# A change to a kernel

A Trainium2 kernel in raw Bass. Each change is traced through the code before it is run; then its result is given, and at the end why.

## The inputs

From the reference program:

~~~python
D_MODEL = 1024
BATCH = 1
SEQ = 256
DEPTH = 2
N_MIXERS = 2
DIFF_HEAD_DIM = 64
DIFF_HEADS = D_MODEL // (2 * DIFF_HEAD_DIM)
MOBA_HEAD_DIM = 64
MOBA_HEADS = D_MODEL // MOBA_HEAD_DIM
MOBA_BLOCK = 256
MOBA_TOPK = 3
Q_BLOCK = 128
MOBA_Q_CHUNK = 16
D_FF = 2816
N_EXPERTS = 8
TOP_K_EXPERTS = 2
D_EXPERT = 3584
NORM_EPS = 1e-6
SUBLN_EPS = 1e-5
N_DIFF_LAYERS = (DEPTH + 1) // 2
N_MOBA_LAYERS = DEPTH // 2
kernel_name = 'hybrid_diffattn_moba_moe_trunk'
_drawn_inputs = setup_inputs
def setup_inputs(seed: int = 0) -> dict:
    key = jax.random.key(seed)
    ks = jax.random.split(key, 18)
    D = D_MODEL
    nrm = jax.random.normal
    return {
        'x': nrm(ks[0], (BATCH, SEQ, D), jnp.float32),
        'norm_mix': 1.0 + 0.02 * nrm(ks[1], (DEPTH, D), jnp.float32),
        'norm_ffn': 1.0 + 0.02 * nrm(ks[2], (DEPTH, D), jnp.float32),
        'diff_w_qkv': nrm(ks[3], (N_DIFF_LAYERS, D, 3 * D), jnp.float32) * D ** -0.5,
        'diff_w_o': nrm(ks[4], (N_DIFF_LAYERS, D, D), jnp.float32) * D ** -0.5,
        'diff_lambda': 0.1 * nrm(ks[5], (N_DIFF_LAYERS, 4, DIFF_HEAD_DIM), jnp.float32),
        'diff_subln': 1.0 + 0.02 * nrm(ks[6], (N_DIFF_LAYERS, 2 * DIFF_HEAD_DIM), jnp.float32),
        'moba_w_qkv': nrm(ks[7], (N_MOBA_LAYERS, D, 3 * D), jnp.float32) * D ** -0.5,
        'moba_w_o': nrm(ks[8], (N_MOBA_LAYERS, D, D), jnp.float32) * D ** -0.5,
        'ffn_w_gate': nrm(ks[9], (N_DIFF_LAYERS, D, D_FF), jnp.float32) * D ** -0.5,
        'ffn_w_up': nrm(ks[10], (N_DIFF_LAYERS, D, D_FF), jnp.float32) * D ** -0.5,
        'ffn_w_down': nrm(ks[11], (N_DIFF_LAYERS, D_FF, D), jnp.float32) * D_FF ** -0.5,
        'moe_router': nrm(ks[12], (N_MOBA_LAYERS, D, N_EXPERTS), jnp.float32) * D ** -0.5,
        'moe_w_gate': nrm(ks[13], (N_MOBA_LAYERS, N_EXPERTS, D, D_EXPERT), jnp.float32) * D ** -0.5,
        'moe_w_up': nrm(ks[14], (N_MOBA_LAYERS, N_EXPERTS, D, D_EXPERT), jnp.float32) * D ** -0.5,
        'moe_w_down': nrm(ks[15], (N_MOBA_LAYERS, N_EXPERTS, D_EXPERT, D), jnp.float32) * D_EXPERT ** -0.5,
        'final_norm': 1.0 + 0.02 * nrm(ks[16], (D,), jnp.float32),
    }
def setup_inputs(seed=0):
    import zlib
    import numpy as np
    out = dict(_drawn_inputs(seed))
    spreads = {}
    factors = {}
    for name, (base, spread) in spreads.items():
        noise = np.random.default_rng([zlib.crc32(name.encode()), seed]).standard_normal(out[name].shape)
        drawn = base * np.exp(spread * noise) if base else spread * noise
        out[name] = __import__('jax').numpy.asarray(drawn.astype(out[name].dtype))
    for name, factor in factors.items():
        out[name] = (out[name] * factor).astype(out[name].dtype)
    return out
~~~

## The kernel

This version passes the check below. Parts that the changes do not touch are left out, as marked.

~~~python
import math
from contextlib import ExitStack
import numpy as np
import concourse.bass as bass
from concourse import mybir
F32 = mybir.dt.float32
F32R = mybir.dt.float32r
I32 = mybir.dt.int32
U32 = mybir.dt.uint32
ALU = mybir.AluOpType
ACT = mybir.ActivationFunctionType
AX = mybir.AxisListType
P = 128
GROUP = 512
RING = 7
HL = 12
AHEAD = 8
# ... lines 18 to 20 left out
def trunk(nc, x, norm_mix, norm_ffn, diff_w_qkv, diff_w_o, diff_lambda, diff_subln, moba_w_qkv, moba_w_o,
          ffn_w_gate, ffn_w_up, ffn_w_down, moe_router, moe_w_gate, moe_w_up, moe_w_down, final_norm, out):
    _, T, D = x.shape
    TB = T // P
    KD = D // P
    FF = ffn_w_gate.shape[2]
    E, DE = moe_w_gate.shape[1], moe_w_gate.shape[3]
    W = 512
    NF = -(-FF // W)
# ... lines 30 to 44 left out
    QKV = [("qk", 0), ("v", 0), ("qk", 1), ("qk", 2), ("v", 1), ("qk", 3)]
# ... lines 46 to 68 left out
    NS = len(slots)
# ... lines 70 to 72 left out
    NG = first_group[NS]
# ... lines 74 to 99 left out
    MAX_ITEMS = E + 3
# ... lines 101 to 104 left out
    with ExitStack() as ctx:
        def sb(name, shape, dt=F32, stack=ctx):
            return stack.enter_context(nc.sbuf_tensor(name, shape, dt))
        def sem(name):
            return ctx.enter_context(nc.semaphore(name))
        raw = ExitStack()
        ring = [sb(f"ring{r}", [P, SLOT], F32, raw) for r in range(RING)]
        raw.close()
        wlo = [sb(f"wlo{r}", [P, SLOT], F32R) for r in range(RING)]
# ... lines 114 to 120 stand in the diff
        resT = sb("resT", [P, KD, T])
        rowbuf = sb("rowbuf", [P, TB, D])
        rt = sb("rt", [P, KD, E])
        expert_no = sb("expert_no", [P, E])
        ident = sb("ident", [P, P])
        ones = sb("ones", [P, P])
        before = sb("before", [P, P])
        slotno = sb("slotno", [P, P])
        gain_rows = sb("gain_rows", [40, P])
        gain_cols = sb("gain_cols", [P, 40])
        small = sb("small", [P, 16])
        ssq = sb("ssq", [P, 2, TB])
        rstd = sb("rstd", [P, 2, TB])
# ... lines 134 to 165 left out
        ihi = sb("ihi", [P, KD, P], F32R)
        ilo = sb("ilo", [P, KD, P], F32R)
        yhi = sb("yhi", [P, D], F32R)
# ... lines 169 to 174 left out
        rt_parts = sb("rt_parts", [P, KD, 2 * E], F32R)
# ... lines 176 to 179 left out
        logitT = sb("logitT", [2 * E, T])
        count = pickT[:, :].rearrange("p (a t) -> p a t", a=2)
        chosen = sb("chosen", [P, 2, TB, E])
        member = sb("member", [P, TB, E], F32R)
        pos = sb("pos", [P, 3, E])
        over = sb("over", [P, 5 + E])
        over2 = sb("over2", [P, 2 + E])
        over4 = sb("over4", [P, 4 + E])
        over_before = sb("over_before", [P, E])
        far = sb("far", [P, TB, E])
        jump = sb("jump", [P, E])
        key_jump = sb("key_jump", [P, 2, TB])
        jump_base = sb("jump_base", [P, E])
        first_place = sb("first_place", [P, E])
        place = sb("place", [P, TB, E])
        taken = sb("taken", [P, 2, TB, E])
        hit = sb("hit", [P, 3, E])
        key = sb("key", [P, 2, TB])
        pairs = sb("pairs", [P, 2, TB, 2])
        row_of = sb("row_of", [P, 2, TB], U32)
# ... lines 200 to 204 left out
        extra_f = sb("extra_f", [P, 4])
        extra = sb("extra", [P, 4], I32)
        psA = ctx.enter_context(nc.psum_tensor("psA", [P, 2, W], F32))
        psB = ctx.enter_context(nc.psum_tensor("psB", [P, 2, W], F32))
        psY = ctx.enter_context(nc.psum_tensor("psY", [P, 4, W], F32))
        x_rows = nc.dram_tensor("x_rows", [T + 1, D], F32, kind="Internal").ap()
        out_rows_of = nc.dram_tensor("out_rows_of", [(MAX_ITEMS + 1) * P, D], F32, kind="Internal").ap()
# ... lines 212 to 221 left out
        group_used = sem("group_used")
# ... lines 223 to 231 left out
        sq_done = sem("sq_done")
        sq_added = sem("sq_added")
        norm_mm = sem("norm_mm")
        norm_eps = sem("norm_eps")
        norm_set = sem("norm_set")
# ... lines 237 to 268 left out
        block_done = sem("block_done")
        block_added = sem("block_added")
        thi_done = sem("thi_done")
        tlo_done = sem("tlo_done")
        rowT_mm = sem("rowT_mm")
        rows_set = sem("rows_set")
        logit_mm = sem("logit_mm")
        logitT_out = sem("logitT_out")
        count_set = sem("count_set")
        rowhi_done = sem("rowhi_done")
        rowlo_done = sem("rowlo_done")
# ... lines 280 to 285 left out
        place_set = sem("place_set")
        pos_set = sem("pos_set")
        table_set = sem("table_set")
        pick_set = sem("pick_set")
        gather_mm = sem("gather_mm")
# ... lines 291 to 297 stand in the diff
        table_in = sem("table_in")
        token_set = sem("token_set")
        slot_rows_in = sem("slot_rows_in")
        gate_set = sem("gate_set")
        y_out = sem("y_out")
        y_stored = sem("y_stored")
# ... lines 304 to 315 left out
        stored = sem("stored")
        block = ctx.enter_context(nc.Block())
        def repeat(ap, dim, n):
            layout = [list(d) for d in ap.ap]
# ... lines 320 to 325 stand in the diff
            return t[:, :, :].rearrange("p b n -> p (b n)")[:, 0:w * TB]
        def hid_parts(c):
            if c % 2 == 0:
                return hhi, hlo
            return [t[:, :, :].rearrange("p (b a) n -> p b (a n)", a=2) for t in (ihi, ilo)]
        def blocks(t, first, n):
            return t[:, first:first + n, :].rearrange("p k t -> p (k t)")
        def T_part(which, first, n):
            return blocks(hid_parts(first // 4)[which], first % 4, n)
        def f(ap):
            return ap.bitcast(F32)
# ... lines 337 to 363 left out
        def out_row(tb):
            return blocks(resT, tb * KD // TB, KD // TB)
        def n_items(eng):
            eng.wait_ge(table_set, 1)
            return eng.value_load(extra[0:1, 0:1], min_val=0, max_val=3) + E
        def slot_landed(i, j):
            last = max(s for s in range(NS) if s % RING == (NS + j) % RING)
# ... lines 371 to 375 left out
        GAIN_ROW = (0, 2 * KD, KD, 3 * KD)
        NORM_OF = {0: 0, 2: 1, 3: 2}
        ADDED = {2: 0, 3: 4}
        PARTS = [(half, tb) for half in range(2) for tb in range(TB)]
        def turned(b, q):
            if b == 0:
                return psY[:, q, :]
            return psA[:, q, :] if q < 2 else psY[:, q - 2, :]
        def raw_block(b, q):
            return psY[:, q, :] if b == 0 else blocks(resT, 2 * q, 2)
        def four(ps):
            return ps[:, :, :].rearrange("p b (a t) -> p (b a) t", t=T)
        def half_of(t, half):
            return t[:, :, half * W:(half + 1) * W]
# ... lines 390 to 395 stand in the diff
                sp.dma_start(rowbuf[:, tb, :], x[0, tb * P:(tb + 1) * P, :]).then_inc(x_in[tb], 16)
            for s, (src, groups) in enumerate(slots):
                if s == 2:
                    sp.dma_start(lam, diff_lambda[0].partition_broadcast(P)).then_inc(lam_in, 16)
                    sp.dma_start(rt[:, :, :], moe_router[0].rearrange("(k p) e -> p k e", p=P)).then_inc(router_in, 16)
                if s >= RING:
                    sp.wait_ge(group_used, first_group[s - RING + 1])
                dst = ring[s % RING][:, 0:groups * GROUP]
                if s in paired:
                    dst = dst.rearrange("p (k a n) -> p k a n", a=2, n=T)
                    first = 0
                    if s == 0:
                        for j in range(3):
                            ks = slice(2 * j, 2 * j + 2)
                            for a in range(2):
                                sp.dma_start(dst[:, ks, a, :], src[:, ks, a, :]).then_inc(head_in[j], 16)
                        first = 6
                    for a in range(2):
                        sp.dma_start(dst[:, first:, a, :], src[:, first:, a, :]).then_inc(slot_full[s % RING], 16)
                else:
                    dst = dst.rearrange("p (k n) -> p k n", n=src.shape[2])
                    sp.dma_start(dst, src).then_inc(slot_full[s % RING], 16)
            used_past = sp.alloc_register("used_past")
            sp.reg_mov(used_past, NG + GS * (1 - RING))
            def load(r, dst, src):
                sp.wait_ge(group_used, used_past)
                sp.dma_start(dst, src).then_inc(slot_full[r], 16)
                sp.reg_add(used_past, used_past, GS)
            def item(i, e):
                for j, (kind, c) in enumerate(item_slots):
                    r = (NS + j) % RING
                    if kind == "down":
                        src = moe_w_down[0][e, c * W:(c + 1) * W, :].rearrange("(g p) n -> p g n", p=P)
                    else:
                        w = moe_w_gate if kind == "gate" else moe_w_up
                        src = w[0][e, :, c * W:(c + 1) * W].rearrange("(k p) n -> p k n", p=P)
# ... lines 432 to 442 stand in the diff
            r = NS % RING
            load(r, ring[r][:, :].rearrange("p (k n) -> p k n", n=W), cols(moe_w_gate[0], KD, 0, W))
            for tb in range(TB):
                sp.wait_ge(out_rows, tb + 1)
                sp.dma_start(out[0, tb * P:(tb + 1) * P, :], out_row(tb)).then_inc(stored, 16)
            sp.wait_ge(stored, 16 * TB)
        @block.scalar
        def _(act):
            split = [0]
            def split_to(n):
                n = min(-(-n // lo_piece(n)) * lo_piece(n), NG)
                while split[0] < n:
                    m, size = split[0], hi_piece(split[0])
                    s, g = group_of[m]
                    if s == 0 and g < 6:
                        act.wait_ge(head_in[g // 2], 32)
                    elif s == 0 or g == 0:
                        act.wait_ge(slot_full[s % RING], full_at[s])
                    if m >= HL:
                        act.wait_ge(group_used, m + size - HL)
                    nc.scalar.copy(hi_of(m, size), part_of(ring, s, g, size)).then_inc(hi_done, size)
                    split[0] += size
            def squares(b, q):
# ... lines 466 to 469 left out
                if q >= 2:
                    act.wait_ge(sq_added, 4 * NORM_OF[b] + q - 1)
                nc.scalar.activation(sq_next if q else sq_first, blocks(resT, 2 * q, 2), ACT.Square,
                                     scale=D ** -0.5).then_inc(sq_done, 1)
            def normed_hi(b, q):
# ... lines 475 to 478 left out
                for a in range(2):
                    col = GAIN_ROW[NORM_OF[b]] + 2 * q + a
                    ins = nc.scalar.activation(xhi[:, 2 * q + a, :], raw_block(b, q)[:, a * T:(a + 1) * T], ACT.Copy,
                                               scale=gain_cols[:, col:col + 1])
                ins.then_inc(xhi_done, 1)
            def heads_hi(b, first, last):
                for q in range(first, last):
                    bank = turned(b, q)
                    act.wait_ge(turn_done, TURNS[b] + q + 1)
                    if b == 1:
                        ins = nc.scalar.activation(blocks(xhi, 2 * q, 2), bank, ACT.Copy,
                                                   scale=gain_cols[:, 4 * KD:4 * KD + 1])
# ... lines 491 to 493 left out
            def exps(layer, u):
                n = UNITS * layer + u
                keys = (u % TB + 1) * P
                for i in range(2):
                    act.wait_ge(min_done, 2 * n + i + 1)
                    ins = nc.scalar.activation(probs[:, u % 2, i, 0:keys], psY[:, i, 0:keys], ACT.Exp,
                                               scale=-1.0, bias=score_min[:, layer, u, i:i + 1],
                                               accum_out=prob_sum[:, layer, u, i:i + 1])
                ins.then_inc(exp_done, 1)
            def copy_probT(layer, u):
                n = UNITS * layer + u
                blocks = (u % TB + 1) * (1 if layer == 0 else 2)
# ... lines 506 to 524 left out
            def copy_values(layer, idx):
# ... lines 526 to 529 left out
                for tb in range(TB):
                    ins = nc.scalar.activation(val[:, tb, half * W:(half + 1) * W], ps[:, tb, :], ACT.Copy,
                                               scale=rstd_all[:, T + tb:T + tb + 1])
# ... lines 533 to 543 left out
            for layer in range(2):
# ... lines 545 to 596 left out
                for c in range(NF):
# ... lines 598 to 601 left out
                    last = down_slot[c - 1] if 0 < c < NF - 1 else up_slot[c]
# ... lines 603 to 606 left out
                    nc.scalar.copy(flat(hid_parts(c)[0], w), flat(hidT, w)).then_inc(hhi_done, 1)
# ... lines 608 to 615 left out
            nc.scalar.copy(rt_parts[:, :, 0:E], rt[:, :, :]).then_inc(rt_split, 1)
            nc.scalar.copy(ident_r[:, :], ident[:, :])
            nc.scalar.copy(count[:, 0, :], ones[:, :])
            nc.scalar.copy(count[:, 1, :], before[:, :]).then_inc(count_set, 1)
            def item_split(i, first, last):
                for m in range(first, last, 2):
                    j, g = m // GS, m % GS
                    if g == 0:
                        act.wait_ge(slot_full[(NS + j) % RING], slot_landed(i, j))
# ... lines 625 to 634 stand in the diff
                act.wait_ge(m_hidT, i * NE + (c + 1))
# ... lines 636 to 691 stand in the diff
                    stop = GS * (item_slot["gate", c] + 1) + AHEAD
                    item_split(i, done, stop)
                    done = stop
                    if c:
                        hidden_hi(i, c - 1)
                    act.wait_ge(group_used, used_at(i, stop - AHEAD))
                    nc.scalar.activation(hid, psA[:, 0, :], ACT.Silu).then_inc(m_silu, 1)
# ... lines 699 to 707 left out
            for half in range(2):
                act.wait_ge(group_used, used_at(n, 4 * half - 4))
                nc.scalar.activation(yhi[:, half * W:(half + 1) * W], psY[:, half, :], ACT.Copy,
                                     scale=gate_of_slot[:, 0:1]).then_inc(yhi_done, 1)
# ... lines 712 to 718 left out
        def _(pool):
            links = [0]
            def link(ins):
                links[0] += 1
                ins.then_inc(chain_pool, 1)
                pool.wait_ge(chain_pool, links[0])
# ... lines 725 to 751 left out
            def root(norm, at):
                pool.wait_ge(norm_eps, norm + 1)
                nc.gpsimd.tensor_tensor(at, at, halfneg[:, 0:TB], ALU.pow).then_inc(norm_set, 1)
# ... lines 755 to 769 left out
            nc.gpsimd.memset(f(yhi[:, :]), 0.0).then_inc(zero_set, 1)
            pool.wait_ge(zero_set, 1)
            pool.dma_start(x_rows[T:T + 1, :], f(yhi[0:1, :])).then_inc(scratch_set, 16)
            pool.dma_start(table_of.rearrange("(p b) c -> p (b c)", p=P),
                           table[:, :, :].rearrange("p b c -> p (b c)")).then_inc(scratch_set, 16)
# ... lines 775 to 777 left out
            nc.gpsimd.tensor_scalar(first_place[:, :], expert_no[:, :], float(P), None, ALU.mult)
            nc.gpsimd.tensor_scalar(jump_base[:, :], expert_no[:, :], -float(P), float(P * (E - 1)), ALU.mult,
                                    ALU.add).then_inc(scales_set, 1)
            root(3, rstd[:, 0, :])
            tt = nc.gpsimd.tensor_tensor
            pool.wait_ge(pos_set, 1)
            link(nc.gpsimd.tensor_scalar(over[:, 5:5 + E], pos[:, 2, :], float(P), None, ALU.is_gt))
# ... lines 785 to 791 stand in the diff
            link(tt(hit[:, :, :], hit[:, :, :], repeat(over[:, 5:5 + E], 1, 3), ALU.mult))
            link(tt(hit[:, :, :], hit[:, :, :], repeat(expert_no[:, :], 1, 3), ALU.mult))
# ... lines 794 to 808 stand in the diff
                                                 pairs[:, a, tb, :], None).then_inc(pairs_out, 16)
            pool.wait_ge(pairs_out, 16 * 4)
            pool.dma_start(table[:, :, :], table_of.rearrange("(b p) c -> p b c", p=P)).then_inc(table_in, 16)
            pool.wait_ge(table_in, 16)
            n = n_items(pool)
            with pool.Fori(0, n) as i:
                pool.wait_ge(y_out, i + 1)
                nc.gpsimd.tensor_copy(gate_of_slot[:, :], table[:, bass.ds(i + 1, 1), 1]).then_inc(gate_set, 1)
                pool.wait_ge(gather_mm, 2 * i + 2)
                nc.gpsimd.tensor_copy(token_of[:, :], table[:, bass.ds(i + 2, 1), 0]).then_inc(token_set, 1)
                pool.wait_ge(table_in, 16)
                pool.wait_ge(token_set, i + 1)
                nc.gpsimd.indirect_dma_start(slot_rows[:, :], None, x_rows[:, :],
                                             bass.IndirectOffsetOnAxis(token_of[:, 0:1], 0)).then_inc(slot_rows_in, 16)
            nc.gpsimd.tensor_copy(last_token[:, 0:1], table[:, bass.ds(n, 1), 0])
            link(nc.gpsimd.tensor_copy(last_token[:, 1:2], table[:, bass.ds(n, 1), 0]))
            pool.wait_ge(y_stored, 16 * (n + 1))
# ... lines 826 to 829 left out
            for a in range(2):
                if a:
                    pool.wait_ge(back_in, 16 * TB)
                for tb in range(TB):
                    nc.gpsimd.indirect_dma_start(rowbuf[:, tb, :], None, out_rows_of[:, :],
                                                 bass.IndirectOffsetOnAxis(row_of[:, a, tb:tb + 1], 0),
                                                 compute_op=ALU.add).then_inc(back_in, 16)
# ... lines 837 to 844 left out
        def _(dve):
            links = [0]
            def link(ins):
                links[0] += 1
                ins.then_inc(chain_dve, 1)
                dve.wait_ge(chain_dve, links[0])
# ... lines 851 to 860 left out
            def normed_lo(b, q):
                dve.wait_ge(xhi_done, 4 * b + q + 1)
                for a in range(2):
                    k, col = 2 * q + a, GAIN_ROW[NORM_OF[b]] + 2 * q + a
# ... lines 865 to 868 left out
            def heads_lo(b, first, last):
                for q in range(first, last):
                    bank = turned(b, q)
# ... lines 872 to 879 left out
            def add_block(bank, q, signal, n=1):
                r = blocks(resT, 2 * q, 2)
                nc.vector.tensor_tensor(r, bank, r, ALU.add).then_inc(signal, n)
            def add_squares(norm, q, part):
                dve.wait_ge(sq_done, 4 * norm + q + 1)
                if q >= 2:
                    dve.wait_ge(sq_added, 4 * norm + q - 1)
                nc.vector.tensor_tensor(sq_first, sq_first, part, ALU.add).then_inc(sq_added, 1)
# ... lines 888 to 892 left out
            def norm_column(norm):
                dve.wait_ge(norm_mm, norm + 1)
                if norm < 3:
                    dst, src = rstd_all[:, T:T + TB], psY[:, 3, T:T + TB]
# ... lines 897 to 978 left out
            for layer in range(2):
# ... lines 980 to 1060 left out
                for c in range(NF):
# ... lines 1062 to 1077 left out
                    last = down_slot[c - 1] if 0 < c < NF - 1 else up_slot[c]
# ... lines 1079 to 1091 left out
            def item_halve(i, first, last, step=4):
                for m in range(first, last, step):
                    j, g = m // GS, m % GS
                    dve.wait_ge(hi_done, used_at(i, m + step))
                    nc.vector.tensor_tensor(item_part(wlo, j, g, step), item_part(ring, j, g, step),
                                            f(hi_of(NG + m, step)), ALU.subtract).then_inc(lo_done, step)
            def raw_lo(first, n):
                dve.wait_ge(thi_done, first + n)
                nc.vector.tensor_tensor(T_part(1, first, n), blocks(resT, first, n), f(T_part(0, first, n)),
                                        ALU.subtract).then_inc(tlo_done, n)
            def rows_lo(half):
                dve.wait_ge(rowhi_done, half + 1)
                for tb in range(TB):
                    ins = nc.vector.scalar_tensor_tensor(
                        out=half_rows(xlo, half)[:, tb, :], in0=rowbuf[:, tb, half * W:(half + 1) * W],
                        scalar=rstd[:, 0, tb:tb + 1], in1=f(half_rows(xhi, half)[:, tb, :]), op0=ALU.mult, op1=ALU.subtract)
                ins.then_inc(rowlo_done, 1)
            halve_to(NG)
# ... lines 1110 to 1133 stand in the diff
            dve.wait_ge(logit_half, 1)
            link(nc.vector.tensor_tensor(logit[:, :, :], pair[:, :, 1, :], logit[:, :, :], ALU.add))
            for tb in range(TB):
                ins = nc.vector.max(top[:, tb, :], logit[:, tb, :])
# ... lines 1138 to 1144 left out
            nc.vector.tensor_tensor(member[:, :, :], chosen[:, 0, :, :], chosen[:, 1, :, :], ALU.add).then_inc(member_set, 1)
# ... lines 1146 to 1148 left out
            nc.vector.tensor_tensor(place[:, :, :], psA[:, 0, 0:TB * E].rearrange("p (b e) -> p b e", e=E),
                                    repeat(first_place[:, :], 1, TB), ALU.add).then_inc(place_set, 1)
            dve.wait_ge(place_set, 1)
            link(nc.vector.tensor_tensor(taken[:, :, :, :], chosen[:, :, :, :], repeat(place[:, :, :], 1, 2), ALU.mult))
            link(nc.vector.tensor_reduce(out=key[:, :, :], in_=taken[:, :, :, :], axis=AX.X, op=ALU.add))
            def first_one_hots():
                for tb in range(TB):
                    ins = nc.vector.tensor_scalar(eqA[:, tb, :], slotno[:, :], key[:, 0, tb:tb + 1], None, ALU.is_equal)
                ins.then_inc(pick_set, 1)
            def one_hots():
                dve.wait_ge(pick_set, 1)
                for tb in range(TB):
                    ins = nc.vector.scalar_tensor_tensor(
                        out=pick[:, tb, :], in0=slotno[:, :], scalar=key[:, 1, tb:tb + 1], in1=eqA[:, tb, :],
# ... lines 1163 to 1173 stand in the diff
                nc.vector.tensor_tensor(hlo[:, :, place_of(c)], psB[:, 1, :].rearrange("p (b t) -> p b t", t=P),
                                        f(hhi[:, :, place_of(c)]), ALU.subtract).then_inc(m_hlo, 1)
            first_one_hots()
# ... lines 1177 to 1201 stand in the diff
                done = AHEAD
                for c in range(NE):
                    stop = GS * (item_slot["gate", c] + 1) + AHEAD
                    item_halve(i, done, stop)
                    if c:
                        hidden_lo(i, c - 1)
                    done, stop = stop, GS * (item_slot["up", c] + 1) + AHEAD
# ... lines 1209 to 1211 left out
                    dve.wait_ge(group_used, used_at(i, stop - AHEAD))
                    nc.vector.tensor_tensor(hid, psB[:, 0, :], hid, ALU.mult).then_inc(m_hid, 1)
# ... lines 1214 to 1221 left out
            for half in range(2):
                ws = slice(half * W, (half + 1) * W)
                dve.wait_ge(yhi_done, half + 1)
                nc.vector.scalar_tensor_tensor(out=ylo[:, ws], in0=psY[:, half, :], scalar=gate_of_slot[:, 0:1],
                                               in1=f(yhi[:, ws]), op0=ALU.mult, op1=ALU.subtract).then_inc(ylo_done, 1)
            dve.wait_ge(back_in, 16 * 2 * TB)
            for part, (half, tb) in enumerate(PARTS):
                dve.wait_ge(scatter_mm, part + 1)
                ps, r = psA[:, half, :] if tb else psY[:, 2 + half, :], rowbuf[:, tb, half * W:(half + 1) * W]
                nc.vector.tensor_tensor(r, ps, r, ALU.add).then_inc(add_done, 1)
# ... lines 1232 to 1237 left out
        def _(pe):
            mm = nc.tensor.matmul
# ... lines 1240 to 1290 left out
            def qkv_group(layer, idx, g):
                kind, j = QKV[idx]
                if g == 0 and idx >= 2:
                    last, at = QKV[idx - 2]
# ... lines 1295 to 1362 left out
            def weigh_values(layer, u):
# ... lines 1364 to 1369 left out
                wide = P // heads
                for i in range(heads):
                    for kb in range(tb + 1):
                        c = pair * P + i * wide
# ... lines 1374 to 1382 stand in the diff
            nc.tensor.transpose(psA[:, 0, 0:4 * KD + 1], gain_rows[0:4 * KD + 1, :],
                                ident[0:4 * KD + 1, 0:4 * KD + 1]).then_inc(gains_T, 1)
            pe.wait_ge(consts, 1)
            for tb in range(TB):
                pe.wait_ge(x_in[tb], 16)
                for k in range(KD):
                    ins = nc.tensor.transpose(psY[:, k // 2, k % 2 * T + tb * P:k % 2 * T + (tb + 1) * P],
# ... lines 1390 to 1457 left out
            ins.then_inc(block_done, 1)
            for fb in range(4):
                for n in (end - 5, end - 2, end - 1):
                    ins = last_block(n, fb, n == end - 1)
                if fb == 1:
                    ins.then_inc(block_done, 1)
                if fb == 3:
                    ins.then_inc(group_used, 5)
            def turn_rows(half, tb):
                for k in range(4 * half, 4 * half + 4):
# ... lines 1468 to 1495 stand in the diff
            mm(psA[:, 0, E:2 * E], count[:, 1, :], member[:, 1, :], start=True, stop=False)
# ... lines 1497 to 1509 stand in the diff
                if part:
                    ins.then_inc(gather_mm, 1)
            def turn_slots(i, q):
                pe.wait_ge(slot_rows_in, 16 * i)
                for k in range(4 * q, 4 * q + 4):
                    ins = nc.tensor.transpose(psY[:, 2 + q, (k % 4) * P:(k % 4 + 1) * P], slot_rows[:, k * P:(k + 1) * P],
                                              ident[:, :])
                ins.then_inc(gather_mm, 1)
# ... lines 1518 to 1522 left out
            def item_slot_products(i, j):
# ... lines 1524 to 1530 left out
                for g in range(GS):
# ... lines 1532 to 1540 left out
                    if j == 0:
                        pe.wait_ge(ilo_done, KD * i + (g + 1))
                    if kind == "down":
                        half, k = divmod(g, FBW) if j == IS - 1 else (g % 2, g // 2)
                        ins = three(psY[:, half, :], hhi[:, k, place_of(c)], hlo[:, k, place_of(c)], wh, wl,
                                    c == 0 and k == 0, c == NE - 1 and k == FBW - 1)
                    else:
# ... lines 1548 to 1561 stand in the diff
                    item_slot_products(i, j)
                    if kind == "gate" and c:
                        hidden_turn(i, c - 1)
            pe.wait_ge(ilo_done, KD * n + KD)
# ... lines 1566 to 1587 left out
~~~

## The check

Each version is built for the chip and then run in the instruction-level simulator with its race detector on. The run must end, and the outputs must be finite and agree with the reference within bounds. A version can fail by a data race, a semaphore race, a deadlock, NaN or inf, wrong values, a read of memory that it has not written, or a refusal by the build. The simulator fills memory that was never written with NaN and refuses most reads of bytes that still belong to an earlier tile.

## Change 1, to the kernel above

~~~diff
--- before.py
+++ after.py
@@ -114,7 +114,6 @@
         whi = sb("whi", [P, HL, GROUP], F32R)
         items = ExitStack()
         slot_rows = sb("slot_rows", [P, D], F32, items)
-        y_rows = sb("y_rows", [P, D], F32, items)
         items.close()
         xhi = sb("xhi", [P, KD, T], F32R)
         xlo = sb("xlo", [P, KD, T], F32R)
@@ -291,7 +290,6 @@
         ihi_done = sem("ihi_done")
         ilo_done = sem("ilo_done")
         zero_set = sem("zero_set")
-        xn_set = sem("xn_set")
         scratch_set = sem("scratch_set")
         pairs_set = sem("pairs_set")
         pairs_out = sem("pairs_out")
@@ -320,6 +318,8 @@
             return bass.AP(ap.tensor, ap.offset, layout[:dim] + [[0, n]] + layout[dim:])
         def half_rows(t, half):
             return t[:, :, :].rearrange("p k t -> p (k t)").rearrange("p (b h n) -> p b h n", b=TB, n=W)[:, :, half, :]
+        def row_parts(t, tb):
+            return t[:, :, :].rearrange("p k t -> p (k t)")[:, tb * D:(tb + 1) * D]
         def place_of(c):
             return slice(c % 2 * P, c % 2 * P + P)
         def flat(t, w):
@@ -390,6 +390,10 @@
         def half_of_bank(half):
             return psY[:, 2 * half:2 * half + 2, :]
         sq_first, sq_next = blocks(hidT, 0, 2), blocks(hidT, 2, 2)
+        raw_sq = (sq_first, sq_next, rowbuf[:, 1, 0:W], rowbuf[:, 1, W:D])
+        SUMMED = 4 * 3 + 2
+        def slot_bank(i, q):
+            return psY[:, q, :] if i is None else psY[:, 2 + q, :]
         @block.sync
         def _(sp):
             for tb in range(TB):
@@ -432,11 +436,12 @@
                     load(r, ring[r][:, :].rearrange("p (k n) -> p k n", n=src.shape[2]), src)
                     if j == RING:
                         sp.wait_ge(y_out, i + 1)
-                        sp.dma_start(out_rows_of[bass.ds(i * P, P), :], y_rows[:, :]).then_inc(y_stored, 16)
+                        sp.dma_start(out_rows_of[bass.ds(i * P, P), :], out_row(0)).then_inc(y_stored, 16)
             with sp.Fori(0, E) as i:
                 item(i, i)
             n = n_items(sp)
             with sp.If(n > E):
+                sp.wait_ge(table_set, 2)
                 with sp.Fori(E, n) as i:
                     e = sp.value_load(extra[0:1, bass.ds(i - (E - 1), 1)], min_val=0, max_val=E - 1)
                     item(i, e)
@@ -625,10 +630,10 @@
                     act.wait_ge(group_used, used_at(i, m + 2 - HL))
                     nc.scalar.copy(hi_of(NG + m, 2), item_part(ring, j, g, 2)).then_inc(hi_done, 2)
             def gather_hi(i, q):
-                act.wait_ge(gather_mm, 2 * i + (q + 1))
+                act.wait_ge(gather_mm, q + 1 if i is None else 2 * i + (q + 1))
                 for a in range(4):
                     col = GAIN_ROW[3] + 4 * q + a
-                    ins = nc.scalar.activation(ihi[:, 4 * q + a, :], psY[:, 2 + q, a * P:(a + 1) * P], ACT.Copy,
+                    ins = nc.scalar.activation(ihi[:, 4 * q + a, :], slot_bank(i, q)[:, a * P:(a + 1) * P], ACT.Copy,
                                                scale=gain_cols[:, col:col + 1])
                 ins.then_inc(ihi_done, 1)
             def hidden_hi(i, c):
@@ -636,56 +641,57 @@
                 nc.scalar.copy(hhi[:, :, place_of(c)], psB[:, 1, :].rearrange("p (b t) -> p b t", t=P)).then_inc(m_hhi, 1)
             def raw_hi(first, n):
                 nc.scalar.copy(T_part(0, first, n), blocks(resT, first, n)).then_inc(thi_done, n)
-            def raw_square(dst, first):
-                nc.scalar.activation(dst, blocks(resT, first, 2), ACT.Square, scale=D ** -0.5).then_inc(sq_done, 1)
-            split_to(NG)
-            item_split(0, 0, AHEAD // 2)
-            for q in range(2):
-                act.wait_ge(block_added, 2 * q + 2)
-                raw_hi(2 * q, 2)
-            for q in range(2):
-                raw_square(sq_next if q else sq_first, 2 * q)
-            act.wait_ge(zero_set, 1)
-            act.dma_start(out_rows_of[E * P:(MAX_ITEMS + 1) * P, :].rearrange("(b p) n -> p b n", p=P),
-                          repeat(f(yhi[:, :]), 1, MAX_ITEMS + 1 - E)).then_inc(y_stored, 16)
-            act.wait_ge(block_added, 6)
-            raw_hi(4, 2)
-            act.wait_ge(sq_added, 4 * 3 + 1)
-            raw_square(sq_next, 4)
-            for k in range(6, KD):
-                act.wait_ge(block_added, k + 1)
-                raw_hi(k, 1)
-            raw_square(rowbuf[:, 1, W:D], 6)
-            act.wait_ge(logit_mm, 1)
-            nc.scalar.copy(logitT[:, :], psA[0:2 * E, 0, 0:T]).then_inc(logitT_out, 1)
-            for half in range(2):
+            def raw_square(q):
+                nc.scalar.activation(raw_sq[q], blocks(resT, 2 * q, 2), ACT.Square, scale=D ** -0.5).then_inc(sq_done, 1)
+            def rows_out(half):
                 act.wait_ge(rowT_mm, 2 * half + 2)
-                if half == 1:
-                    act.wait_ge(sq_added, 4 * 3 + 3)
                 nc.scalar.copy(half_of(rowbuf, half), half_of_bank(half)).then_inc(rows_set, 1)
-                if half == 0:
-                    item_split(0, AHEAD // 2, AHEAD - 2)
-            act.wait_ge(place_set, 1)
-            nc.scalar.copy(pos[:, :, :], psA[:, 0, 0:3 * E].rearrange("p (b e) -> p b e", e=E)).then_inc(pos_set, 1)
-            act.wait_ge(norm_set, 4)
-            for half in range(2):
+            def rows_hi(half):
                 act.wait_ge(rows_set, half + 1)
                 for tb in range(TB):
                     ins = nc.scalar.activation(half_rows(xhi, half)[:, tb, :], rowbuf[:, tb, half * W:(half + 1) * W],
                                                ACT.Copy, scale=rstd[:, 0, tb:tb + 1])
                 ins.then_inc(rowhi_done, 1)
+            split_to(NG)
+            item_split(0, 0, AHEAD - 2)
+            for q in range(2):
+                act.wait_ge(block_added, 2 * q + 2)
+                raw_hi(2 * q, 2)
+            raw_square(0)
+            act.wait_ge(block_added, 6)
+            raw_hi(4, 2)
+            raw_square(1)
+            raw_square(2)
+            for k in range(6, KD):
+                act.wait_ge(block_added, k + 1)
+                raw_hi(k, 1)
+            raw_square(3)
+            act.wait_ge(logit_mm, 1)
+            nc.scalar.copy(logitT[:, :], psA[0:2 * E, 0, 0:T]).then_inc(logitT_out, 1)
+            act.wait_ge(sq_added, SUMMED)
+            rows_out(0)
+            act.wait_ge(zero_set, 1)
+            act.dma_start(out_rows_of[E * P:(MAX_ITEMS + 1) * P, :].rearrange("(b p) n -> p b n", p=P),
+                          repeat(f(yhi[:, :]), 1, MAX_ITEMS + 1 - E)).then_inc(y_stored, 16)
+            act.wait_ge(norm_set, 4)
+            rows_hi(0)
+            act.wait_ge(place_set, 1)
+            nc.scalar.copy(pos[:, :, :], psA[:, 0, 0:3 * E].rearrange("p (b e) -> p b e", e=E)).then_inc(pos_set, 1)
+            rows_out(1)
+            rows_hi(1)
             act.wait_ge(wdiff, 1)
             nc.scalar.activation(wtmp[:, 0, :], wtmp[:, 1, :], ACT.Exp).then_inc(wexp, 1)
             nc.scalar.activation(small[:, 8:9], ones[:, 0:1], ACT.Silu)
             for q in range(2):
-                gather_hi(0, q)
+                gather_hi(None, q)
             n = n_items(act)
             with act.Fori(0, n) as i:
                 item_split(i, AHEAD - 2, AHEAD)
                 act.wait_ge(gate_set, i + 1)
                 act.wait_ge(y_stored, 16 * (i + 1))
+                act.wait_ge(ilo_done, KD * (i + 1))
                 act.wait_ge(group_used, used_at(i, 0))
-                nc.scalar.activation(y_rows[:, :], psY[:, 0:2, :].rearrange("p b n -> p (b n)"), ACT.Copy,
+                nc.scalar.activation(out_row(0), psY[:, 0:2, :].rearrange("p b n -> p (b n)"), ACT.Copy,
                                      scale=gate_of_slot[:, 0:1]).then_inc(y_out, 1)
                 done = AHEAD
                 for c in range(NE):
@@ -785,7 +791,11 @@
             link(tt(over2[:, 2:2 + E], over[:, 4:4 + E], over[:, 3:3 + E], ALU.add))
             link(tt(over4[:, 4:4 + E], over2[:, 2:2 + E], over2[:, 0:E], ALU.add))
             link(tt(over_before[:, :], over4[:, 4:4 + E], over4[:, 0:E], ALU.add))
-            tt(extra_f[:, 0:1], over_before[:, E - 1:E], over[:, 4 + E:5 + E], ALU.add)
+            link(tt(extra_f[:, 0:1], over_before[:, E - 1:E], over[:, 4 + E:5 + E], ALU.add))
+            nc.gpsimd.tensor_copy(extra[:, 0:1], extra_f[:, 0:1]).then_inc(table_set, 1)
+            pool.wait_ge(rowhi_done, 2)
+            for tb in range(TB):
+                pool.dma_start(x_rows[tb * P:(tb + 1) * P, :], f(row_parts(xhi, tb))).then_inc(scratch_set, 16)
             for s in range(3):
                 ins = nc.gpsimd.tensor_scalar(hit[:, s, :], over_before[:, :], float(s), None, ALU.is_equal)
             link(ins)
@@ -794,15 +804,25 @@
             for w in (4, 2):
                 link(tt(hit[:, :, 0:w], hit[:, :, 0:w], hit[:, :, w:2 * w], ALU.add))
             link(tt(extra_f[:, 1:4], hit[:, :, 0], hit[:, :, 1], ALU.add))
-            nc.gpsimd.tensor_copy(extra[:, :], extra_f[:, :]).then_inc(table_set, 1)
-            pool.wait_ge(rows_set, 2)
+            nc.gpsimd.tensor_copy(extra[:, 1:4], extra_f[:, 1:4]).then_inc(table_set, 1)
+            link(nc.gpsimd.tensor_scalar(jump[:, :], over_before[:, :], float(P), None, ALU.mult))
+            link(tt(jump[:, :], jump[:, :], jump_base[:, :], ALU.add))
+            link(nc.gpsimd.tensor_scalar(far[:, :, :], pos[:, 0:TB, :], float(P), None, ALU.is_ge))
+            link(tt(far[:, :, :], far[:, :, :], repeat(jump[:, :], 1, TB), ALU.mult))
+            pool.wait_ge(pick_set, 2)
+            link(tt(taken[:, :, :, :], chosen[:, :, :, :], repeat(far[:, :, :], 1, 2), ALU.mult))
+            for w in (4, 2, 1):
+                link(tt(taken[:, :, :, 0:w], taken[:, :, :, 0:w], taken[:, :, :, w:2 * w], ALU.add))
+            link(tt(key_jump[:, :, :], key[:, :, :], taken[:, :, :, 0], ALU.add))
+            link(nc.gpsimd.tensor_scalar(key_jump[:, :, :], key_jump[:, :, :], float(P), None, ALU.add))
+            nc.gpsimd.tensor_copy(row_of[:, :, :], key_jump[:, :, :]).then_inc(pairs_set, 1)
+            pool.wait_ge(rowlo_done, 2)
+            pool.wait_ge(scratch_set, 16 * 4)
             for tb in range(TB):
-                tt(out_row(tb), rowbuf[:, tb, :], repeat(rstd[:, 0, tb], 1, D), ALU.mult).then_inc(xn_set, 1)
-            for tb in range(TB):
-                pool.wait_ge(xn_set, tb + 1)
-                pool.dma_start(x_rows[tb * P:(tb + 1) * P, :], out_row(tb)).then_inc(scratch_set, 16)
+                pool.dma_start(x_rows[tb * P:(tb + 1) * P, :], f(row_parts(xlo, tb)),
+                               accum_op=ALU.add).then_inc(scratch_set, 16)
             pool.wait_ge(pairs_set, 2)
-            pool.wait_ge(scratch_set, 16 * 4)
+            pool.wait_ge(scratch_set, 16 * 6)
             for a in range(2):
                 for tb in range(TB):
                     nc.gpsimd.indirect_dma_start(table_of[:, :], bass.IndirectOffsetOnAxis(row_of[:, a, tb:tb + 1], 0),
@@ -1110,24 +1130,26 @@
             dve.wait_ge(rt_split, 1)
             nc.vector.tensor_tensor(rt_parts[:, :, E:2 * E], rt[:, :, :], f(rt_parts[:, :, 0:E]),
                                     ALU.subtract).then_inc(rt_split, 1)
-            item_halve(0, 0, AHEAD // 2)
+            item_halve(0, 0, AHEAD // 2, 2)
             dve.wait_ge(block_done, 1)
             for q in range(2):
                 add_block(psA[:, q, :], q, block_added, 2)
+            dve.wait_ge(block_done, 2)
+            add_block(psB[:, 0, :], 2, block_added, 2)
             for q in range(2):
                 raw_lo(2 * q, 2)
-            add_squares(3, 1, sq_next)
-            dve.wait_ge(block_done, 2)
-            add_block(psB[:, 0, :], 2, block_added, 2)
-            raw_lo(4, 2)
             dve.wait_ge(group_used, NG)
             for a in range(2):
                 r = resT[:, 6 + a, :]
                 nc.vector.tensor_tensor(r, psB[:, 1, a * T:(a + 1) * T], r, ALU.add).then_inc(block_added, 1)
+            raw_lo(4, 2)
             for a in range(2):
                 raw_lo(6 + a, 1)
-            add_squares(3, 2, sq_next)
-            add_squares(3, 3, rowbuf[:, 1, W:D])
+            for q in range(2):
+                dve.wait_ge(sq_done, 4 * 3 + 2 * q + 2)
+                if q:
+                    dve.wait_ge(sq_added, SUMMED - 1)
+                nc.vector.tensor_tensor(raw_sq[q], raw_sq[2 * q], raw_sq[2 * q + 1], ALU.add).then_inc(sq_added, 1)
             dve.wait_ge(logit_mm, 2)
             pair = psA[:, 1, 0:2 * TB * E].rearrange("p (b h e) -> p b h e", h=2, e=E)
             nc.vector.tensor_copy(logit[:, :, :], pair[:, :, 0, :]).then_inc(logit_half, 1)
@@ -1163,11 +1185,11 @@
                         op0=ALU.is_equal, op1=ALU.add)
                 ins.then_inc(pick_set, 1)
             def gather_lo(i, q):
-                dve.wait_ge(ihi_done, 2 * i + (q + 1))
+                dve.wait_ge(ihi_done, q + 1 if i is None else 2 * i + (q + 1))
                 for a in range(4):
                     k, col = 4 * q + a, GAIN_ROW[3] + 4 * q + a
                     nc.vector.scalar_tensor_tensor(
-                        out=ilo[:, k, :], in0=psY[:, 2 + q, a * P:(a + 1) * P], scalar=gain_cols[:, col:col + 1],
+                        out=ilo[:, k, :], in0=slot_bank(i, q)[:, a * P:(a + 1) * P], scalar=gain_cols[:, col:col + 1],
                         in1=f(ihi[:, k, :]), op0=ALU.mult, op1=ALU.subtract).then_inc(ilo_done, 1)
             def hidden_lo(i, c):
                 dve.wait_ge(m_hhi, i * NE + (c + 1))
@@ -1177,25 +1199,16 @@
             one_hots()
             rows_lo(0)
             nc.vector.tensor_tensor(wtmp[:, 0, :], top[:, :, 1], top[:, :, 0], ALU.subtract).then_inc(wtmp_set, 1)
+            item_halve(0, AHEAD // 2, AHEAD - 2, 2)
             dve.wait_ge(wtmp_set, 1)
             nc.vector.tensor_tensor(wtmp[:, 1, :], wtmp[:, 0, :], rstd[:, 0, :], ALU.mult).then_inc(wdiff, 1)
             rows_lo(1)
-            item_halve(0, AHEAD // 2, AHEAD - 2, 2)
-            dve.wait_ge(table_set, 1)
-            link(nc.vector.scalar_tensor_tensor(out=jump[:, :], in0=over_before[:, :], scalar=float(P),
-                                                in1=jump_base[:, :], op0=ALU.mult, op1=ALU.add))
-            link(nc.vector.scalar_tensor_tensor(out=far[:, :, :], in0=pos[:, 0:TB, :], scalar=float(P),
-                                                in1=repeat(jump[:, :], 1, TB), op0=ALU.is_ge, op1=ALU.mult))
-            link(nc.vector.tensor_tensor(taken[:, :, :, :], chosen[:, :, :, :], repeat(far[:, :, :], 1, 2), ALU.mult))
-            link(nc.vector.tensor_reduce(out=key_jump[:, :, :], in_=taken[:, :, :, :], axis=AX.X, op=ALU.add))
-            nc.vector.scalar_tensor_tensor(out=row_of[:, :, :], in0=key[:, :, :], scalar=float(P), in1=key_jump[:, :, :],
-                                           op0=ALU.add, op1=ALU.add).then_inc(pairs_set, 1)
+            gather_lo(None, 0)
             dve.wait_ge(wexp, 1)
             link(nc.vector.tensor_scalar(wtmp[:, 1, :], wtmp[:, 0, :], 1.0, None, ALU.add))
             link(nc.vector.reciprocal(pairs[:, 0, :, 1], wtmp[:, 1, :]))
             nc.vector.tensor_tensor(pairs[:, 1, :, 1], pairs[:, 0, :, 1], wtmp[:, 0, :], ALU.mult).then_inc(pairs_set, 1)
-            for q in range(2):
-                gather_lo(0, q)
+            gather_lo(None, 1)
             n = n_items(dve)
             with dve.Fori(0, n) as i:
                 item_halve(i, AHEAD - 2, AHEAD, 2)
@@ -1374,9 +1387,9 @@
                         ins = mm(psY[:, 3, i * wide:(i + 1) * wide], probsT[:, u % 2, i * (tb + 1) + kb, :],
                                  val[:, kb, c:c + wide], start=kb == 0, stop=kb == tb)
                 ins.then_inc(pv_done, 1)
-            def keep_clock(n):
+            def keep_clock(n, bank=None):
                 for _ in range(n):
-                    nc.tensor.transpose(psB[:, 1, 0:P], ident[:, :], ident[:, :])
+                    nc.tensor.transpose((psB[:, 1, :] if bank is None else bank)[:, 0:P], ident[:, :], ident[:, :])
             pe.wait_ge(ident_set, 1)
             keep_clock(16)
             pe.wait_ge(gains_in, 16 * 3)
@@ -1468,28 +1481,31 @@
                     ins = nc.tensor.transpose(psY[:, 2 * half + tb, k % 4 * P:(k % 4 + 1) * P],
                                               resT[:, k, tb * P:(tb + 1) * P], ident[:, :])
                 ins.then_inc(rowT_mm, 1)
+            def logits(first, last):
+                for k in range(first, last):
+                    pe.wait_ge(tlo_done, k + 1)
+                    for which in (0, 1):
+                        ins = mm(psA[0:2 * E, 0, 0:T], rt_parts[:, k, :], T_part(which, k, 1),
+                                 start=k == 0 and which == 0, stop=k == KD - 1 and which == 1)
+                return ins
             pe.wait_ge(rt_split, 2)
-            for k in range(KD):
-                pe.wait_ge(tlo_done, k + 1)
-                for which in (0, 1):
-                    ins = mm(psA[0:2 * E, 0, 0:T], rt_parts[:, k, :], T_part(which, k, 1), start=k == 0 and which == 0,
-                             stop=k == KD - 1 and which == 1)
-            ins.then_inc(logit_mm, 1)
-            turn_rows(0, 0)
+            logits(0, 4)
+            keep_clock(4, psA[:, 1, :])
+            logits(4, KD).then_inc(logit_mm, 1)
+            for tb in range(TB):
+                turn_rows(0, tb)
             pe.wait_ge(logitT_out, 1)
             for tb in range(TB):
                 ins = nc.tensor.transpose(psA[:, 1, 2 * tb * E:2 * (tb + 1) * E], logitT[:, tb * P:(tb + 1) * P],
                                           ident[0:2 * E, 0:2 * E])
             ins.then_inc(logit_mm, 1)
-            turn_rows(0, 1)
-            pe.wait_ge(sq_added, 4 * 3 + 3)
-            for tb in range(TB):
-                for a in range(2):
-                    ins = mm(psB[:, 0, tb:tb + 1], sq_first[:, a * T + tb * P:a * T + (tb + 1) * P], ones[:, 0:1],
-                             start=a == 0, stop=a == 1)
+            pe.wait_ge(sq_added, SUMMED)
+            for q in range(2):
+                for tb in range(TB):
+                    for a in range(2):
+                        ins = mm(psB[:, 0, tb:tb + 1], raw_sq[q][:, a * T + tb * P:a * T + (tb + 1) * P], ones[:, 0:1],
+                                 start=q == 0 and tb == 0 and a == 0, stop=q == 1 and a == 1, skip_group_check=True)
             ins.then_inc(norm_mm, 1)
-            for tb in range(TB):
-                turn_rows(1, tb)
             pe.wait_ge(count_set, 1)
             pe.wait_ge(member_set, 1)
             mm(psA[:, 0, 0:E], count[:, 1, :], member[:, 0, :], start=True, stop=True)
@@ -1497,13 +1513,15 @@
             mm(psA[:, 0, E:2 * E], count[:, 0, :], member[:, 0, :], start=False, stop=True)
             mm(psA[:, 0, 2 * E:3 * E], count[:, 0, :], member[:, 0, :], start=True, stop=False)
             mm(psA[:, 0, 2 * E:3 * E], count[:, 0, :], member[:, 1, :], start=False, stop=True).then_inc(pos_mm, 1)
+            for tb in range(TB):
+                turn_rows(1, tb)
             rows_hi = xhi[:, :, :].rearrange("p k t -> p (k t)")
             rows_lo = xlo[:, :, :].rearrange("p k t -> p (k t)")
             def gather_part(q, part):
                 rows_ = (rows_hi, rows_lo)[part]
                 for tb in range(TB):
                     for k in range(4 * q, 4 * q + 4):
-                        ins = mm(psY[:, 2 + q, (k % 4) * P:(k % 4 + 1) * P],
+                        ins = mm(psY[:, q, (k % 4) * P:(k % 4 + 1) * P],
                                  rows_[:, tb * D + k * P:tb * D + (k + 1) * P], pick[:, tb, :],
                                  start=part == 0 and tb == 0 and k % 4 == 0, stop=part == 1 and tb == TB - 1,
                                  skip_group_check=True)
@@ -1548,14 +1566,15 @@
                         ps = (psA if kind == "gate" else psB)[:, 0, :]
                         ins = three(ps, ihi[:, g, :], ilo[:, g, :], wh, wl, g == 0, g == KD - 1)
                     ins.then_inc(group_used, 1)
-            keep_clock(10)
+            keep_clock(9)
             pe.wait_ge(pick_set, 2)
             for q in range(2):
                 pe.wait_ge(rowhi_done, q + 1)
                 gather_part(q, 0)
-            for q in range(2):
+                keep_clock(4)
                 pe.wait_ge(rowlo_done, q + 1)
                 gather_part(q, 1)
+            keep_clock(8)
             n = n_items(pe)
             with pe.Fori(0, n) as i:
                 for j, (kind, c) in enumerate(item_slots):
~~~

### Trace

1. Hunks in order.
- `y_rows` is dropped; `slot_rows` keeps its place over `xhi`.
- `xn_set` is dropped.
- `row_parts`, `raw_sq`, `SUMMED` and `slot_bank` are added.
- SP stores `out_row(0)` and waits for `table_set` 2 inside the `If`.
- ACT: `gather_hi(None, q)` reads `psY` banks 0 and 1, squares go to four buffers, row copies are reordered, and y is written to `out_row(0)` behind `ilo_done`.
- Pool: `extra` is written in two parts, `x_rows` is built from `xhi` plus an accumulating DMA of `xlo`, and the row numbers are computed here.
- DVE: adds are reordered, squares are summed in two instructions, the row number code is removed, and `gather_lo` is split.
- PE: `keep_clock` takes a bank, logits are split, norm products accumulate four pieces, `turn_rows` moves, and the gather goes to `psY[:, q, :]`.

2. Squares. Is the count right? Norm 3 starts at 12 in both semaphores, as the old `4 * 3 + 1` and `4 * norm + q + 1` show. ACT raises `sq_done` to 13, 14, 15, 16. DVE at q=0 waits for 14, adds `raw_sq[0]` and `raw_sq[1]`, and raises `sq_added` to 13. At q=1 it waits for 16 and for `SUMMED - 1` = 13, so overwriting `raw_sq[1]` follows its read. `sq_added` ends at 14 = `SUMMED`. PE and `rows_out(0)` wait for that, so `rowbuf[:, 1, 0:W]` is free before the row copy fills it. The new square into that half follows `block_added` 6; the printed earlier reader is the transpose of x. Other uses of that half are in left-out lines.

3. Norm products. `start` is set only for q=0, tb=0, a=0. The Trainium skill's PSUM page says that this clears the bits of the whole bank in the quadrants written, and the output covers 128 partitions. Column 1 then finds its bits clear and overwrites; later products add. Column 0 keeps its sum because no second `start` occurs. The sum is right.

4. Early ACT and DVE order. `item_split(0, 0, 6)` now stands before `raw_hi`. At m=4 it waits for `used_at(0, -6)`, which is NG-6. PE raises the last five groups together, so NG-5 is reached before the final blocks, and no later ACT step is needed for it. No cycle appears. The totals of `lo_done` stay 4, then 6. `block_added` still goes 2, 4, 6, 7, 8, and `raw_hi(4, 2)` still waits for 6. DVE's `raw_lo(4, 2)` moves behind `group_used` NG, which is later than before. What PE still reads of the `hhi` and `ihi` areas lies partly in left-out lines; the printed gates on those writes are not weaker, except that ACT's `zero_set` wait moved later, and what Pool waits for before that memset is left out.

5. Logits with `keep_clock(4, psA[:, 1, :])` in between. The open group lies in `psA` bank 0, the dummies in bank 1. DVE's read of bank 1 by `add_block` precedes `tlo_done` 4. Later transposes overwrite the dummy values in the 32 columns that DVE reads. That place is sound.

6. Row turning. `turn_rows(0, tb)` fills `psY` 0 and 1; ACT copies at `rowT_mm` 2. PE reaches the norm products after `logitT_out`, which ACT gives before its `SUMMED` wait. `norm_set` 4 follows `norm_mm`. The position products follow `member_set`; `turn_rows(1, tb)` fills banks 2 and 3 and brings `rowT_mm` to 4. ACT takes `pos` after `place_set`, then `rows_out(1)`. All waits point backwards.

7. Initial gather. Does PE overwrite `psY` 0 or 1 while ACT reads it? PE waits for `rowhi_done` 1, which ACT raises after `rows_out(0)`. Each q opens and closes its own bank. `gather_mm` becomes 1, then 2. ACT reads bank 0 while PE writes bank 1. DVE reads bank 0 after `ihi_done` 1, when ACT has moved to bank 1, so no bank is shared by two engines. DVE's `gather_lo(None, 0)` stands before its `wexp` wait; ACT gives `wexp` before `gather_hi`, needing only `wdiff`, which is earlier on DVE.

8. First loop trip. ACT reads `psY[:, 0:2, :]`, where DVE may still be in `gather_lo(None, 1)`. `act.wait_ge(ilo_done, KD * (i + 1))` needs 8 at i=0: both halves give four each. At i=1 it needs 16, at the last trip 8n, all raised in the preceding trip. The stored values of trip 0 are finite and go to row block 0, while `row_of` adds P, so nobody fetches them.

9. `out_row(0)` is `resT[:, 0:4, :]`, 1024 columns. Last readers are ACT's squares, DVE's `raw_lo` and PE's `turn_rows`; ACT waited for `rowT_mm` 2 and 4, and PE's transposes come after `tlo_done` 8. Reuse across trips is closed by `y_stored` 16(i+1). The final output rows come after Pool's `y_stored` 16(n+1) and `back_in`.

10. Pool's `x_rows`. `rowhi_done` 2 precedes the DMAs of `xhi`. Two older DMAs and these two give 64; `pool.wait_ge(scratch_set, 16 * 4)` comes before the accumulate, and `rowlo_done` 2 too. The Trainium skill's DMA page demands such a wait and allows accumulation only from GpSimd, which holds. The two accumulates touch disjoint rows, and 96 is awaited before the table scatter and so before any gather. `row_parts` columns `tb*D` match the layout of `half_rows`. The first `slot_rows` write over `xhi` needs `gather_mm` 2 and follows 96. The keyword `accum_op` appears nowhere else printed; the Trainium skill does not say how it is spelled.

11. Row numbers on Pool. `jump` = 128·over_before + jump_base; `far` = (pos ≥ 128)·jump, the old formula. `pick_set` 2 comes after DVE's link on `key`, so `taken` is free. Widths 4, 2, 1 sum eight experts into index 0. Then key + jump + 128 goes to U32. Each dependent pair is linked, and no operand is in PSUM. `pairs_set` gets one increment each from Pool and DVE; the wait for 2 needs both.

12. `extra`. Column 0 is written before `table_set` 1, which `n_items` awaits; columns 1 to 3 before 2, which SP awaits inside the `If`. The writes are disjoint, and both increments are Pool's in order.

13. Weighing. No fault was found on the printed lines. The riskiest new access is the y copy through `psY` 0 and 1 into `resT`, closed by `act.wait_ge(ilo_done, KD * (i + 1))` and the `rowT_mm` waits. Remaining doubt lies in left-out uses of `rowbuf[:, 1, 0:W]`, the moved `zero_set` wait and the `accum_op` keyword. The forecast is a pass.

Verdict before the run: it passes the check (chance of passing: 78 in 100).

### Result

The version passed the check. It also gave the right result on a Trainium2 chip.

## Why change 1 passed

A near version failed with a data race:

~~~text
PsumBankConflict: PSUM bank conflict (core 0): Activation READ(psY) and the earlier DVE READ(psY) both use PSUM bank 4, partitions 0-31, and nothing orders them: the earlier instruction is DVE instruction #516 and engine Activation is only synchronized with DVE instructions through #512.
[cut]
~~~

From that version to this one:

~~~diff
--- before.py
+++ after.py
@@ -115,5 +115,4 @@
         items = ExitStack()
         slot_rows = sb("slot_rows", [P, D], F32, items)
-        y_rows = sb("y_rows", [P, D], F32, items)
         items.close()
         xhi = sb("xhi", [P, KD, T], F32R)
@@ -438,5 +437,5 @@
                     if j == RING:
                         sp.wait_ge(y_out, i + 1)
-                        sp.dma_start(out_rows_of[bass.ds(i * P, P), :], y_rows[:, :]).then_inc(y_stored, 16)
+                        sp.dma_start(out_rows_of[bass.ds(i * P, P), :], out_row(0)).then_inc(y_stored, 16)
             with sp.Fori(0, E) as i:
                 item(i, i)
@@ -691,6 +690,7 @@
                 act.wait_ge(gate_set, i + 1)
                 act.wait_ge(y_stored, 16 * (i + 1))
+                act.wait_ge(ilo_done, KD * (i + 1))
                 act.wait_ge(group_used, used_at(i, 0))
-                nc.scalar.activation(y_rows[:, :], psY[:, 0:2, :].rearrange("p b n -> p (b n)"), ACT.Copy,
+                nc.scalar.activation(out_row(0), psY[:, 0:2, :].rearrange("p b n -> p (b n)"), ACT.Copy,
                                      scale=gate_of_slot[:, 0:1]).then_inc(y_out, 1)
                 done = AHEAD
~~~

The riskiest access is ACT's first y copy, which reads `psY[:, 0:2, :]`. The change moves the initial gather from `psY[:, 2 + q, :]` to `psY[:, q, :]`, so DVE's `gather_lo(None, q)` now reads the banks that this copy reads. In the kernel before the change those reads used other banks.

The near version lacks `act.wait_ge(ilo_done, KD * (i + 1))`. Its message names ACT and DVE reads of `psY` in bank 4. With `psA` and `psB` taking two banks each, that is likely `psY[:, 0, :]`, and DVE #516 is likely the last of the four instructions of `gather_lo(None, 0)`. ACT was ordered only through #512, likely the last `rows_lo(1)` instruction: ACT's `gather_mm` wait reaches it through PE's `rowlo_done` wait.

The added wait needs 8 at i=0, which all eight `gather_lo` increments together supply. The rule comes from the Trainium skill's PSUM page and the message: two engines may not touch one bank and quadrant at once, two reads included.

The other lines that differ put y in `out_row(0)` instead of `y_rows`. They change the copy's destination, while the message concerns its `psY` source.

The trace in hindsight. The forecast was right. Step 8 decided it: it asked whether DVE may still be reading and closed this with the `ilo_done` wait, recounted as 8 at i=0 and 16 at i=1. It named `gather_lo(None, 1)`; the message's bank 4 points to the likely pair `gather_lo(None, 0)`, which the same wait covers. The pass settles, for the simulator, the doubts left open: the `accum_op` keyword in step 10, the later `zero_set` wait in step 4 and the other uses of `rowbuf[:, 1, 0:W]` in step 2. Steps 2 and 4 rested partly on left-out lines, and so did step 9's order of the final output rows. The right result on the chip is reported separately.

To carry over. When a change moves a PSUM product to another bank, list every other engine's access to that bank, reads included, and find for each earlier one what orders it before the product, and for each later one what orders it after the last access of the moved product's readers.
